# A change to a kernel

A Trainium2 kernel in Tile. Each change is traced through the code before it is run; then its result is given, and at the end why.

## The inputs

From the reference program:

~~~python
D_MODEL = 1024
BATCH = 1
SEQ = 1024
DEPTH = 1
PLE_DIM = 256
D_FF = 2816
HG_HEADS = 8
HG_DK = 128
HG_DV = 128
HG_WIDTH = HG_HEADS * HG_DK
HG_VWIDTH = HG_HEADS * HG_DV
CHUNK = 64
POOL_WINDOWS = (2, 4, 8, 16)
POOL_GROUPS = 4
POOL_CH = 128
POOL_WIDTH = POOL_GROUPS * POOL_CH
IN_SIZES = (HG_WIDTH, HG_WIDTH, HG_VWIDTH, HG_VWIDTH, POOL_WIDTH, D_MODEL, D_MODEL)
IN_COLS = HG_WIDTH * 2 + HG_VWIDTH * 2 + POOL_WIDTH + 2 * D_MODEL
EPS = 1e-6
kernel_name = "hybrid_hgrn2_pool_macaron_block"
_drawn_inputs = setup_inputs
def setup_inputs(seed: int = 0) -> dict:
    key = jax.random.key(seed)
    ks = jax.random.split(key, 26)
    L = DEPTH
    return {
        "x": jax.random.normal(ks[0], (BATCH, SEQ, D_MODEL), jnp.float32),
        "p": jax.random.normal(ks[1], (DEPTH, BATCH, SEQ, PLE_DIM), jnp.float32),
        "ffn1_norm": _gain(ks[2], (L, D_MODEL)),
        "ffn1_w1": _normal(ks[3], (L, D_MODEL, D_FF), D_MODEL),
        "ffn1_w3": _normal(ks[4], (L, D_MODEL, D_FF), D_MODEL),
        "ffn1_w2": _normal(ks[5], (L, D_FF, D_MODEL), D_FF),
        "mix_norm": _gain(ks[6], (L, D_MODEL)),
        "w_in": _normal(ks[7], (L, D_MODEL, IN_COLS), D_MODEL),
        "hgrn_lb": 0.1 * jax.random.normal(ks[8], (L + 1, HG_WIDTH), jnp.float32),
        "hgrn_onorm": _gain(ks[9], (L, HG_VWIDTH)),
        "w_branch_a": _normal(ks[10], (L, HG_VWIDTH, D_MODEL), HG_VWIDTH),
        "pool_w": _normal(ks[11], (L, POOL_GROUPS, POOL_CH, POOL_CH), POOL_CH),
        "pool_scale": _gain(ks[12], (L, POOL_WIDTH)),
        "w_branch_b": _normal(ks[13], (L, POOL_WIDTH, D_MODEL), POOL_WIDTH),
        "w_out": _normal(ks[14], (L, D_MODEL, D_MODEL), D_MODEL),
        "ffn2_norm": _gain(ks[15], (L, D_MODEL)),
        "ffn2_w1": _normal(ks[16], (L, D_MODEL, D_FF), D_MODEL),
        "ffn2_w3": _normal(ks[17], (L, D_MODEL, D_FF), D_MODEL),
        "ffn2_w2": _normal(ks[18], (L, D_FF, D_MODEL), D_FF),
        "ple_norm": _gain(ks[19], (L, D_MODEL)),
        "ple_w_gate": _normal(ks[20], (L, D_MODEL, D_MODEL), D_MODEL),
        "ple_w_proj": _normal(ks[21], (L, PLE_DIM, D_MODEL), PLE_DIM),
        "ple_post_norm": _gain(ks[22], (L, D_MODEL)),
        "final_norm": _gain(ks[23], (D_MODEL,)),
    }
def setup_inputs(seed=0):
    import zlib
    import numpy as np
    out = dict(_drawn_inputs(seed))
    spreads = {}
    factors = {'ffn1_norm': 6.679,
     'mix_norm': 4.826,
     'hgrn_lb': 8.0,
     'hgrn_onorm': 99.517,
     'pool_scale': 79.926,
     'ffn2_norm': 27.494,
     'ple_norm': 200.0,
     'ple_post_norm': 200.0,
     'final_norm': 24.628}
    for name, (base, spread) in spreads.items():
        noise = np.random.default_rng([zlib.crc32(name.encode()), seed]).standard_normal(out[name].shape)
        drawn = base * np.exp(spread * noise) if base else spread * noise
        out[name] = __import__('jax').numpy.asarray(drawn.astype(out[name].dtype))
    for name, factor in factors.items():
        out[name] = (out[name] * factor).astype(out[name].dtype)
    return out
~~~

## The kernel

This version passes the check below.

~~~python
from contextlib import ExitStack
import concourse.bass as bass
import concourse.tile as tile
from concourse import mybir
from concourse._compat import with_exitstack
from concourse.masks import make_identity
F32 = mybir.dt.float32
F32R = mybir.dt.float32r
BF16 = mybir.dt.bfloat16
U32 = mybir.dt.uint32
U16 = mybir.dt.uint16
AF = mybir.ActivationFunctionType
ALU = mybir.AluOpType
P = 128
T = 1024
D = 1024
NT = T // P
KC = D // P
FC = 22
FP = FC // 2
HEADS = 8
NG = 4
HALF = 512
EPS = 1e-6
LEVELS = (1, 2, 4, 8, 16, 32, 64)
WARM = 34
ROOM = {"a": (1024, 28), "w": (1024, 12), "q": (1024, 4), "u": (512, 8), "h": (512, 5)}
BANKS = {"pA": 3, "pB": 1, "pC": 1, "aux": 3}
L, R = slice(0, HALF), slice(HALF, 2 * HALF)
@with_exitstack
def hybrid_block(ctx: ExitStack, tc: tile.TileContext, a: dict, out: bass.AP):
    nc = tc.nc
    const = ctx.enter_context(tc.tile_pool(name="const", bufs=1))
    sb = ctx.enter_context(tc.tile_pool(name="sb", bufs=1))
    psum = ctx.enter_context(tc.tile_pool(name="psum", bufs=1, space=bass.MemoryType.PSUM))
    dram = ctx.enter_context(tc.tile_pool(name="dram", bufs=1, space=bass.MemoryType.DRAM))
    n_names = [0]
    def name(s):
        n_names[0] += 1
        return f"{s}_{n_names[0]}"
    def t_(tag, s, dt=F32):
        n, bufs = ROOM[tag]
        return sb.tile([P, n], dt, tag=tag, name=name(s), bufs=bufs)
    def bank(tag, s=None):
        return psum.tile([P, HALF], F32, tag=tag, name=name(s or tag), bufs=BANKS[tag])
    def small(s, shape, dt=F32):
        return const.tile(list(shape), dt, tag=s, name=s, bufs=1)
    def in_dram(s, n=HALF):
        return dram.tile([P, n], F32, name=name(s))
    def add(o, x, y):
        nc.vector.tensor_tensor(o, x, y, ALU.add)
    def sub(o, x, y):
        nc.vector.tensor_tensor(o, x, y, ALU.subtract)
    def mul(o, x, y):
        nc.vector.tensor_tensor(o, x, y, ALU.mult)
    def pool_add(o, x, y):
        nc.gpsimd.tensor_tensor(o, x, y, ALU.add)
    def pool_sub(o, x, y):
        nc.gpsimd.tensor_tensor(o, x, y, ALU.subtract)
    ident = small("ident", [P, P])
    make_identity(nc, ident)
    mhalf = small("mhalf", [P, NT])
    nc.vector.memset(mhalf, -0.5)
    masks = {}
    for h in LEVELS[:5]:
        n = 64 // h
        m = small(f"mask{h}", [P, n], BF16)
        nc.gpsimd.memset(m, 1.0)
        for sign, base in ((1, 0), (-1, h - 1)):
            nc.gpsimd.affine_select(
                out=m, in_=m, pattern=[[-sign * 2 * h, n]],
                compare_op=ALU.is_ge, fill=0.0, base=base, channel_multiplier=sign,
            )
        masks[h] = m
    invc = small("invc", [P, 16])
    for t in range(16):
        nc.gpsimd.memset(invc[:, t : t + 1], 1.0 / (t + 1))
    def split(src, hi, lo):
        nc.scalar.copy(hi, src)
        nc.vector.tensor_tensor(lo, src, hi.bitcast(F32), ALU.subtract)
    def hilo(src, tag, s):
        n = src.shape[1]
        hi, lo = t_(tag, s + "h", F32R)[:, :n], t_(tag, s + "l", F32R)[:, :n]
        split(src, hi, lo)
        return hi, lo
    def hilo_half(src, tag, s):
        t = t_(tag, s, F32R)
        n = src.shape[1]
        hi, lo = t[:, :n], t[:, HALF : HALF + n]
        split(src, hi, lo)
        return hi, lo
    def halves(hl, m=HALF):
        n = hl[1].shape[1] // m
        return [(hl[0][:, c], hl[1][:, c]) for c in (slice(i * m, (i + 1) * m) for i in range(n))]
    behind, latest = [None], [None]
    def load(dst, src, at_once=False):
        with ExitStack() as turn:
            if behind[0] is not None and not at_once:
                turn.enter_context(tc.issue_after(behind[0]))
            latest[0] = nc.sync.dma_start(out=dst, in_=src).ins
        return dst
    def store(dst, src):
        latest[0] = nc.sync.dma_start(out=dst, in_=src).ins
    def mm3(ps, ah, al, bh, bl, first, last):
        kw = {"skip_group_check": True}
        nc.tensor.matmul(ps, ah, bh, start=first, stop=False, **kw)
        nc.tensor.matmul(ps, ah, bl, start=False, stop=False, **kw)
        nc.tensor.matmul(ps, al, bh, start=False, stop=last, **kw)
    def chunks(t, n=4):
        return [t[:, c * P : (c + 1) * P] for c in range(n)]
    stat_n = [0]
    def rstd(rs, ss, n):
        nc.vector.tensor_scalar(rs, ss, 1.0 / n, EPS, ALU.mult, ALU.add)
        nc.gpsimd.tensor_tensor(rs, rs, mhalf[:, : rs.shape[1]], ALU.pow)
    def stat(s, n=1):
        return const.tile([P, n], F32, tag=f"{s}{n}", name=name(s), bufs=4)
    def gain_rows(ap, tag="w"):
        return load(t_(tag, "gain"), ap.partition_broadcast(P))
    gains = small("gains", [P, 4, KC])
    load(gains, a["gains"])
    nc.vector.tensor_scalar(gains, gains, float(D) ** 0.5, None, ALU.mult)
    ngains = small("ngains", [P, 3, KC])
    nc.vector.tensor_scalar(ngains, gains[:, :3, :], -1.0, None, ALU.mult)
    NAMES = ("B11", "B21", "B22", "T1", "T2", "T3", "N4")
    def act_first(act, b11, b21):
        tile_ = t_("a", "x0h", F32R), t_("a", "x0l", F32R)
        for c, b in ((L, b11), (R, b21)):
            split(b, tile_[0][:, c], tile_[1][:, c])
        one, two = halves(tile_)
        act["B11"].append(one)
        act["B21"].append(two)
    def act_second(act, b11, b21, p12, b22, g, ng):
        t1, t3 = t_("w", "t1"), t_("w", "t3")
        nc.vector.scalar_tensor_tensor(t1[:, L], p12, g, b11, ALU.mult, ALU.subtract)
        nc.vector.scalar_tensor_tensor(t3[:, L], p12, ng, b22, ALU.mult, ALU.add)
        sub(t1[:, R], b22, t1[:, L])
        sub(t3[:, R], b21, t1[:, R])
        for t, names in ((t1, ("T1", "T2")), (t3, ("T3", "N4"))):
            for n_, hl in zip(names, halves(hilo(t, "a", "x" + names[0]))):
                act[n_].append(hl)
    def new_act():
        return {n_: [] for n_ in NAMES}
    def normed_rows(x, ts):
        res = []
        for t in ts:
            xn = t_("a", "xn")
            ss, rs = stat("ss"), stat("rs")
            nc.scalar.activation(xn, x[t], AF.Square, accum_out=ss)
            nc.vector.tensor_scalar(rs, ss, D * EPS, None, ALU.add)
            nc.gpsimd.tensor_tensor(rs, rs, mhalf[:, :1], ALU.pow)
            nc.scalar.mul(xn, x[t], rs[:, 0:1])
            res.append(xn)
        return res
    def turned(xn, kc, tag="aux"):
        ps = bank(tag, "tr")
        for t in range(4):
            nc.tensor.transpose(ps[:, t * P : (t + 1) * P], xn[t][:, kc * P : (kc + 1) * P], ident)
        return ps
    pow_last = [None]
    def scales(x, ts, whole=False):
        diag = t_("h", "diag")
        for i, t in enumerate(ts):
            ss, rs = stat("ss", 2), stat("rs")
            if whole:
                sq = t_("w", "sq")
                nc.scalar.activation(sq, x[t], AF.Square, accum_out=ss[:, 0:1])
                nc.vector.tensor_scalar(rs, ss[:, 0:1], D * EPS, None, ALU.add)
            else:
                for k, c in ((1, R), (0, L)):
                    sq = t_("h", "sq")
                    nc.scalar.activation(sq, x[t][:, c], AF.Square, accum_out=ss[:, k : k + 1])
                nc.vector.tensor_scalar(rs, ss[:, 0:1], ss[:, 1:2], D * EPS, ALU.add, ALU.add)
            pow_last[0] = nc.gpsimd.tensor_tensor(rs, rs, mhalf[:, :1], ALU.pow).ins
            nc.vector.tensor_scalar(
                diag[:, i * P : (i + 1) * P], ident, rs[:, 0:1], None, ALU.mult
            )
        return diag
    def turned_by(x, ts, diag, kc, tag="aux"):
        ps = bank(tag, "tr")
        for i, t in enumerate(ts):
            c = slice(i * P, (i + 1) * P)
            nc.tensor.matmul(
                ps[:, c], x[t][:, kc * P : (kc + 1) * P], diag[:, c], start=True, stop=True
            )
        return ps
    def norm_act(x, which, tr="aux", beside=None):
        act = new_act()
        b1 = {}
        g = gains[:, which, :]
        ng = ngains[:, which, :]
        xn = []
        def rows():
            xn.extend([scales(x, range(4), True)] if beside else normed_rows(x, range(4)))
        def first():
            for kc in range(KC):
                ps = turned_by(x, range(4), xn[0], kc, tr) if beside else turned(xn, kc, tr)
                b1[kc] = t_(("u", "h")[kc >= 6], "b1")
                if beside and kc % 2:
                    nc.vector.tensor_scalar(b1[kc], ps, g[:, kc : kc + 1], None, ALU.mult)
                else:
                    nc.scalar.mul(b1[kc], ps, g[:, kc : kc + 1])
                if kc % 2:
                    act_first(act, b1[kc - 1], b1[kc])
        def second():
            ts = range(4, 8)
            diag = scales(x, ts)
            yield True
            b22 = []
            for kc in range(1, KC, 2):
                if kc % 4 == 1:
                    both = t_("q", "b22")
                    b22.extend((both[:, L], both[:, R]))
                nc.scalar.mul(b22[kc // 2], turned_by(x, ts, diag, kc), g[:, kc : kc + 1])
                act["B22"].append(hilo_half(b22[kc // 2], "a", "x3"))
            yield True
            for kc in range(0, KC, 2):
                p12 = turned_by(x, ts, diag, kc)
                act_second(act, b1[kc], b1[kc + 1], p12, b22[kc // 2], g[:, kc : kc + 1],
                           ng[:, kc : kc + 1])
                yield True
                if beside:
                    beside(kc)
        return act, rows, first, second
    SIDES = {
        1: ("A11", "B11"), 2: ("A12", "B21"), 3: ("S4", "B22"), 4: ("A22", "N4"),
        5: ("S1", "T1"), 6: ("S2", "T2"), 7: ("S3", "T3"),
    }
    waiting = []
    def flushed():
        while waiting:
            yield from waiting.pop(0)()
    def flush():
        for _ in flushed():
            pass
    def pair(wa, wb, act, tiles, on11, on22, on21, on12, lead=False, late=False,
             third=False, raws=(None, None, None)):
        c1, c2, c3 = tiles
        w = {}
        def product(i, ps, start):
            s, b = SIDES[i]
            hi, lo = w[s]
            for k in range(4):
                c = slice(k * P, (k + 1) * P)
                mm3(ps, hi[:, c], lo[:, c], *act[b][k], start and k == 0, k == 3)
                yield False
        def raw(src, s):
            return load(t_("w", s), src)
        def sums(ra, rb):
            s = t_("w", "s1")
            pool_add(s[:, L], rb[:, L], rb[:, R])
            pool_sub(s[:, R], s[:, L], ra[:, L])
            w["S1"], w["S2"] = halves(hilo(s, "w", "ws"))
            w["A22"] = hilo_half(rb[:, R], "w", "wd")
            pool_sub(rb[:, L], ra[:, L], rb[:, L])
            pool_sub(rb[:, R], ra[:, R], s[:, R])
            w["S3"], w["S4"] = halves(hilo(rb, "w", "wt"))
        if raws[2]:
            w["A11"], w["A12"] = raws[2]
        else:
            ra = raws[0] or raw(wa, "ra")
            w["A11"], w["A12"] = halves(hilo(ra, "a" if lead else "w", "wa"))
        yield True
        if not late:
            sums(ra, raws[1] or raw(wb, "rb"))
        yield True
        pa, pc = bank("pA"), bank("pC")
        for _ in zip(product(1, pa, True), product(2, pc, True)):
            yield False
            yield False
        nc.scalar.copy(c1, pc)
        add(c1, c1, pa)
        on11(c1)
        yield True
        if late:
            sums(raws[2] and raws[0] or raw(wa, "ra"), raws[1] or raw(wb, "rb"))
        yield True
        if third:
            pb = bank("pB")
            yield from product(3, pb, True)
            nc.scalar.copy(c2, pb)
            yield True
        yield from flushed()
        pb = bank("pB")
        yield from product(6, pa, False)
        if third:
            add(c2, c2, pa)
        else:
            nc.scalar.copy(c2, pa)
        yield from product(5, pb, True)
        yield from product(7, pa, False)
        nc.scalar.copy(c3, pa)
        add(c3, c3, pb)
        on22(c3)
        if third:
            add(c2, c2, pb)
        def rest():
            yield from product(4, pa, False)
            on21(pa)
            if not third:
                yield from product(3, pb, False)
                add(c2, c2, pb)
            on12(c2)
        waiting.append(rest)
    def steps(it, n=9):
        for end in it:
            n -= end
            if not n:
                return
    LEADS = 3
    starts, leads = [], []
    begun = []
    def run_pair(*args, raws=(None, None, None), **kw):
        if not starts:
            yield from pair(*args, **kw)
            return
        late = not begun or len(leads) == LEADS - 1
        third = bool(begun) and len(leads) < LEADS - 1
        leads.append(pair(*args, **kw, lead=True, late=late, third=third, raws=raws))
        if len(leads) < LEADS:
            return
        second = starts.pop()
        for it in leads:
            steps(it, 1)
        if not begun:
            begun.append(True)
            steps(leads[0], 2)
            steps(leads[1], 2)
            steps(second)
            steps(leads[2], 2)
            steps(leads[0], 1)
            while leads:
                steps(leads.pop(0))
            return
        steps(leads[0], 1)
        steps(second, 1)
        steps(leads[0], 2)
        steps(second, 1)
        with tc.issue_after(pow_last[0]):
            steps(leads[1], 1)
        steps(leads[1], 2)
        steps(second, 1)
        steps(leads[0], 1)
        steps(second, 1)
        steps(leads[2], 2)
        steps(second, 1)
        steps(second)
        steps(leads[1], 1)
        while leads:
            steps(leads.pop(0))
    ORDER = (1, 2, 5, 6, 3, 7, 4)
    TOK_TAGS = ("pA", "pA", "pA", "pB"), ("pC", "aux", "aux", "aux")
    def tok(items, lhs, rhs, read, between={}, ahead=2):
        banks = [None] * 4, [None] * 4
        def operands(of, i, qs):
            return sum((of(i, q) for q in (qs if isinstance(qs, tuple) else (qs,))), [])
        sides = {lhs: ([], 2), rhs: ([], ahead)}
        def trace(of, at):
            if at < len(items):
                sides[of][0].append(operands(of, *items[at]))
        for at in range(ahead):
            for of, (_, n) in sides.items():
                if at < n:
                    trace(of, at)
        for at, (i, q) in enumerate(items):
            for of, (_, n) in sides.items():
                trace(of, at + n)
            ls, rs = (made.pop(0) for made, _ in sides.values())
            line = int(i in (2, 5, 3))
            start = i in (1, 2, 5) and not any(i == p for p, _ in items[:at])
            last = not any(i == p for p, _ in items[at + 1 :])
            for j in range(4):
                if start:
                    banks[line][j] = bank(TOK_TAGS[line][j])
                ps = banks[line][j]
                c = slice(j * P, (j + 1) * P)
                for k, ((ah, al), (bh, bl)) in enumerate(zip(ls, rs)):
                    mm3(ps, ah[:, c], al[:, c], bh, bl, start and k == 0, last and k == len(ls) - 1)
                if last:
                    read(i, j, ps)
            if (i, q) in between:
                between[i, q]()
    def ffn_up(act, w1, w3, gs, after=None, raws={}):
        chunk = []
        def one(c):
            g, c3 = t_("q", "g"), t_("u", "c3")
            g1, g2 = g[:, L], g[:, R]
            def silu(t):
                nc.scalar.activation(t, t, AF.Silu)
            def on12(t):
                silu(t)
                mul(g2, g2, c3)
                chunk.append((g1, g2))
                if len(chunk) == 2:
                    sums(c // 2)
            steps(run_pair(
                w1[c], w3[c], act, (g1, g2, c3),
                silu, lambda t: None, lambda ps: mul(g1, g1, ps), on12,
                raws=raws.get(c, (None, None, None)),
            ))
        def sums(p):
            (a11, a21), (a12, a22) = chunk
            chunk.clear()
            s1, s2, s3, s4 = (t_("h", f"gs{i}") for i in range(4))
            add(s1, a21, a22)
            sub(s2, s1, a11)
            sub(s3, a11, a21)
            sub(s4, a12, s2)
            for n_, t in (
                ("A11", a11), ("A12", a12), ("A22", a22),
                ("S1", s1), ("S2", s2), ("S3", s3), ("S4", s4),
            ):
                c = slice((p % 2) * HALF, (p % 2 + 1) * HALF)
                store(gs[n_][p // 2][:, c], t)
        for c in range(FC):
            one(c)
            if after and c in after:
                after[c]()
        flush()
    QUARTERS = ("B11", "B12", "B21", "B22")
    def weight_sums(w, to, q, c):
        parts_too = len(to["T1"]) > 2
        b11, b12, b21, b22 = (
            load(t_("u" if parts_too else "h", "q" + n_), w[q][i][:, c])
            for i, n_ in enumerate(QUARTERS)
        )
        yield
        def out(n_, t):
            if not parts_too:
                store(to[n_][q][:, c], t)
                return
            hi = t_("h", "qh", F32R)
            nc.scalar.copy(hi, t)
            sub(t.bitcast(F32R), t, hi.bitcast(F32))
            store(to[n_][q][:, c], hi.bitcast(F32))
            store(to[n_][2 + q][:, c], t)
        t1 = t_("h", "qT1")
        sub(t1, b12, b11)
        sub(b12, b22, b12)
        sub(b22, b22, t1)
        out("T1", t1)
        out("T3", b12)
        if parts_too:
            yield
        sub(b21, b21, b22)
        out("T2", b22)
        out("N4", b21)
        yield
    def sums_of(w, to, at, apart=False):
        todo = {}
        for (q, c), n in zip([(q, c) for q in range(2) for c in (L, R)], at):
            go = weight_sums(w, to, q, c)
            for k in range(-1, 2) if apart else (0, 0):
                todo.setdefault(n + k, []).append(go)
        return {n: (lambda its=its: [next(it) for it in its]) for n, its in todo.items()}
    def ffn_down(x_src, w2, gs, first):
        x = [None] * NT
        there = {}
        def cols(q):
            return slice(0, HALF if q == 5 else 2 * HALF)
        def side(b, q):
            if (b, q) in there:
                return there[b, q]
            c = cols(q)
            if b in QUARTERS:
                t = load(t_("a", "r" + b)[:, c], w2[q][QUARTERS.index(b)][:, c])
            elif b == "T1":
                t = side("B11", q)
                sub(t, side("B12", q), t)
            elif b == "T2":
                t = t_("w", "t2")[:, c]
                sub(t, side("B22", q), side("T1", q))
            elif b == "T3":
                t = side("B12", q)
                sub(t, side("B22", q), t)
            there[b, q] = t
            return t
        def lhs(i, q):
            c = cols(q)
            s = load(t_("a", "gr")[:, c], gs[SIDES[i][0]][q][:, c])
            return halves(hilo(s, "a" if i in (7, 4) else "w", "g"))
        def rhs(i, q):
            b = SIDES[i][1]
            t = side(b, q)
            res = halves(hilo(t, "w", "w2"))
            if b == "T2":
                n4 = there["N4", q] = side("B21", q)
                sub(n4, n4, t)
            if (i, q) in ((1, 3), (2, 3)):
                for t in range(4 * i - 4, 4 * i):
                    x[t] = load(t_("q" if t < 4 else "a", "x"), x_src[t])
            return res
        def read(i, j, ps):
            for t, d in {
                1: ((j, L),), 2: ((j, L),), 6: ((j, R),), 5: ((4 + j, R),), 3: ((j, R),),
                7: ((4 + j, R),), 4: ((4 + j, L),),
            }[i]:
                xs = x[t][:, d]
                nc.vector.scalar_tensor_tensor(xs, ps, 0.5, xs, ALU.mult, ALU.add)
        rows, go = first
        tok([(i, q) for i in ORDER for q in range(6)][:-2] + [(4, (4, 5))], lhs, rhs, read,
            {(3, 5): lambda: rows(x), (7, 5): lambda: go(x)})
        return x
    lbr = small("lbr", [P, 2, HEADS])
    load(lbr, a["hgrn_lb"])
    lmax = small("lmax", [P, HEADS])
    nc.vector.tensor_tensor(lmax, lbr[:, 0, :], lbr[:, 1, :], ALU.max)
    for i in range(2):
        nc.vector.tensor_tensor(lbr[:, i, :], lbr[:, i, :], lmax, ALU.subtract)
    lex = lbr
    nc.scalar.activation(lex, lbr, AF.Exp)
    lsum = lmax
    add(lsum, lex[:, 0, :], lex[:, 1, :])
    nc.vector.reciprocal(lsum, lsum)
    lb = small("lb", [P, HEADS])
    mul(lb, lex[:, 0, :], lsum)
    lb1 = small("lb1", [P, HEADS])
    nc.vector.tensor_scalar(lb1, lb, -1.0, 1.0, ALU.mult, ALU.add)
    e_dram = [in_dram(f"e_dram{t}", D) for t in range(NT)]
    x_dram = [in_dram(f"x_dram{t}", D) for t in range(NT)]
    gs_dram = {n_: [in_dram(f"gs{n_}_{q}", D) for q in range(6)]
               for n_ in ("A11", "A12", "A22", "S1", "S2", "S3", "S4")}
    def two_halves(s, n):
        return [[in_dram(f"{s}{i}_{half}") for half in range(2)] for i in range(n)]
    v_dram, og_dram, o_dram = (two_halves(s, HEADS) for s in ("v_dram", "og_dram", "o_dram"))
    ga_dram, gb_dram, yb_dram, y_dram = (
        two_halves(s, KC) for s in ("ga_dram", "gb_dram", "yb_dram", "y_dram")
    )
    m_dram = two_halves("m_dram", NG)
    wo_dram, wg_dram = (
        {n_: [in_dram(f"{s}{n_}_{q}", D) for q in range(n)] for n_ in ("T1", "T2", "T3", "N4")}
        for s, n in (("wo", 2), ("wg", 4))
    )
    warm = sb.tile([P, HALF], BF16, tag="h", name="warm", bufs=ROOM["h"][1])
    nc.vector.memset(warm, 1.0)
    ps = bank("pA")
    for _ in range(WARM):
        nc.tensor.matmul(ps, warm[:, :P], warm, start=True, stop=True)
    pw_src = (
        a["p"].rearrange("k p t -> p k t"),
        a["ple_w_proj"].rearrange("(k p) d -> p k d", p=P),
    )
    def pw(j, i):
        r = t_("q", "pw")
        load(r.rearrange("p (k n) -> p k n", k=2), pw_src[j][:, :, i * HALF : (i + 1) * HALF])
        return r
    e_ss = small("e_ss", [P, NT, 2])
    def embed(ts):
        for t in ts:
            c = slice((t % 4) * P, (t % 4 + 1) * P)
            for d, b in enumerate(("pB", "aux")):
                ps = bank(b)
                for k in range(2):
                    (ph, pl), (wh, wl) = parts[2 + t // 4][k], parts[d][k]
                    mm3(ps, ph[:, c], pl[:, c], wh, wl, k == 0, k == 1)
                e = t_("u", "e")
                nc.scalar.copy(e, ps)
                store(e_dram[t][:, d * HALF : (d + 1) * HALF], e)
    parts, gp = [], []
    def norm_embed(t):
        if not gp:
            for c in (L, R):
                gp.append(load(t_("u", "gp"), a["ple_post_norm"][c].partition_broadcast(P)))
        es, sq = [], bank("aux", "sq")
        for d, c in enumerate((L, R)):
            es.append(load(t_("u", "e"), e_dram[t][:, c]))
            nc.scalar.activation(sq, es[d], AF.Square, accum_out=e_ss[:, t, d : d + 1])
        rs = stat("rs")
        add(rs, e_ss[:, t, 0:1], e_ss[:, t, 1:2])
        rstd(rs, rs, D)
        for d, c in enumerate((L, R)):
            nc.vector.scalar_tensor_tensor(
                es[d], es[d], rs[:, 0:1], gp[d], ALU.mult, ALU.mult
            )
            store(e_dram[t][:, c], es[d])
    w1, w3 = a["ffn1_w1"], a["ffn1_w3"]
    x = [load(t_("a", "x"), a["x"][t * P : (t + 1) * P, :]) for t in range(4)]
    ra = load(t_("w", "ra"), w1[0])
    x += [load(t_("a", "x"), a["x"][t * P : (t + 1) * P, :]) for t in range(4, NT)]
    parts_of = [(t, pw(j, i)) for j, i, t in ((1, 0, "w"), (1, 1, "w"), (0, 0, "a"), (0, 1, "w"))]
    raws = {c: (load(t_("a", "ra"), w1[c]), None, None) for c in (1, 2)}
    now = {0: range(2), 2: range(2, 6), 4: range(6, 8), 6: ()}
    act, rows_0, first, second = norm_act(x, 0, beside=lambda kc: embed(now[kc]))
    rows_0()
    raws[0] = ra, load(t_("w", "rb"), w3[0]), halves(hilo(ra, "a", "wa"))
    first()
    parts.extend(halves(hilo(r, t, "pw")) for t, r in parts_of)
    starts.append(second())
    ffn_up(act, w1, w3, gs_dram,
           {**{2 + t: (lambda t=t: norm_embed(t)) for t in range(NT)},
            **sums_of(a["w_out"], wo_dram, (10, 12, 14, 16))}, raws)
    mix = {}
    def to_next(which):
        def rows(x):
            mix["act"], rows, mix["first"], mix["second"] = norm_act(x, which)
            rows()
        def go(x):
            mix["first"]()
            for t in range(4):
                store(x_dram[t], x[t])
        return rows, go
    def rest_of(x):
        def second():
            yield from mix["second"]()
            for t in range(4, NT):
                store(x_dram[t], x[t])
        starts.append(second())
        return mix["act"]
    x = ffn_down([a["x"][t * P : (t + 1) * P, :] for t in range(NT)], a["ffn1_w2"], gs_dram,
                 to_next(1))
    act = rest_of(x)
    onorm = load(small("onorm", [P, HEADS]), a["hgrn_onorm"])
    pscale = load(small("pscale", [P, NG]), a["pool_scale"])
    w_in = a["w_in"]
    scores = [small(f"score{i}", [P, 4, P]) for i in range(2)]
    for s in scores:
        nc.vector.memset(s, 0.0)
    Q, F, V, OG, PU, GA, GB = 0, 8, 16, 24, 32, 36, 44
    heads = {}
    def qf_pair(h):
        qk, f = [t_("q", "qk") for _ in range(2)], [t_("u", "f") for _ in range(2)]
        heads[h] = qk, f
        made = set()
        def k_(half):
            if half in made:
                nc.scalar.activation(qk[half][:, R], f[half], AF.Copy, scale=-1.0, bias=1.0)
            made.add(half)
        def q_(half):
            def go(q):
                k = qk[half][:, R]
                nc.scalar.activation(k, q, AF.Sigmoid)
                mul(q, q, k)
                k_(half)
            return go
        def f_(half):
            def go(src):
                nc.scalar.activation(f[half], src, AF.Sigmoid)
                nc.vector.tensor_scalar(
                    f[half], f[half], lb1[:, h : h + 1], lb[:, h : h + 1], ALU.mult, ALU.add
                )
                k_(half)
            return go
        yield from run_pair(w_in[Q + h], w_in[F + h], act, (qk[0][:, L], qk[1][:, L], f[1]),
                 q_(0), f_(1), f_(0), q_(1))
    def out_pair(wa, wb, act_, done):
        c1, c2, c3, c4 = (t_("u", "o") for _ in range(4))
        yield from run_pair(
            wa, wb, act_, (c1, c2, c3),
            lambda s: done(0, 0, c1, c1), lambda s: done(1, 1, c3, c3),
            lambda ps: done(1, 0, c4, ps), lambda s: done(0, 1, c2, c2),
        )
    v_there = set()
    def v_pair(h):
        def done(i, half, t, src):
            if src is not t:
                nc.scalar.copy(t, src)
            store(v_dram[h + i][half], t)
            v_there.add((h + i, half))
        yield from out_pair(w_in[V + h], w_in[V + h + 1], act, done)
    og_there, og_last = set(), [None]
    def og_pair(h):
        def done(i, half, t, src):
            if src is not t:
                nc.scalar.activation(t, src, AF.Sigmoid)
                mul(t, t, src)
            else:
                s = t_("h", "sg")
                nc.scalar.activation(s, t, AF.Sigmoid)
                mul(t, t, s)
            store(og_dram[h + i][half], t)
            og_there.add((h + i, half))
        yield from out_pair(w_in[OG + h], w_in[OG + h + 1], act, done)
    def gate_pair(at, j, dst):
        def done(i, half, t, src):
            nc.scalar.activation(t, src, AF.Sigmoid)
            store(dst[j + i][half], t)
        yield from out_pair(w_in[at + j], w_in[at + j + 1], act, done)
    means, pooled = [], []
    def beside_means(it):
        for part in it:
            yield part
            while means and next(means[0], 0) == 0:
                means.pop(0)
        while means:
            for _ in means.pop(0):
                pass
    def pool_means(g, u):
        win = 2 << g
        cur, sh = u, 1
        while sh < win:
            both = t_("w", "pw")
            nxt = [both[:, L], both[:, R]]
            for half in range(2):
                c, n = cur[half], nxt[half]
                add(n[:, sh:], c[:, sh:], c[:, :-sh])
                if half == 0:
                    nc.vector.tensor_copy(n[:, :sh], c[:, :sh])
                else:
                    add(n[:, :sh], c[:, :sh], cur[0][:, HALF - sh :])
                yield
            cur = nxt
            sh *= 2
        mul(cur[0][:, :win], cur[0][:, :win], invc[:, :win])
        sub(u[0][:, :win], cur[0][:, :win], u[0][:, :win])
        for half in range(2):
            lo = 0 if half else win
            nc.vector.scalar_tensor_tensor(
                u[half][:, lo:], cur[half][:, lo:], 1.0 / win, u[half][:, lo:],
                ALU.mult, ALU.subtract,
            )
            yield
        pooled.append((g, u))
    def pool_maps():
        r = t_("h", "pwr")
        load(r.rearrange("p (g d) -> p g d", g=NG), a["pool_w"].rearrange("g c d -> c g d"))
        wh, wl = hilo_half(r, "w", "pwhl")
        todo = [(g, half, u[half]) for g, u in pooled for half in range(2)]
        pooled.clear()
        parts = [hilo_half(u, "w", "pb") for _, _, u in todo[:3]]
        for _ in range(5):
            yield False
        for i, (g, half, u) in enumerate(todo):
            gc = slice(g * P, (g + 1) * P)
            if i + 3 < len(todo):
                parts.append(hilo_half(todo[i + 3][2], "w", "pb"))
            ps = bank("aux")
            mm3(ps, wh[:, gc], wl[:, gc], *parts.pop(0), True, True)
            nc.scalar.mul(u, ps, pscale[:, g : g + 1])
            store(m_dram[g][half], u)
            yield False
    def pool_pair(g):
        got = {}
        def done(i, half, t, src):
            if src is not t:
                nc.scalar.copy(t, src)
            got[i, half] = t
            for k in range(2):
                if (k, 0) in got and (k, 1) in got:
                    means.append(pool_means(g + k, [got.pop((k, 0)), got.pop((k, 1))]))
        yield from out_pair(w_in[PU + g], w_in[PU + g + 1], act, done)
    states = {}
    decays = [lbr[:, i, :4] for i in range(2)]
    def view(t, offset, dims):
        return bass.AP(t.tensor, t.offset + offset, [list(t.ap[0])] + dims)
    def hgrn(h, half):
        qk, f = heads[h][0][half], heads[h][1][half]
        q, k = qk[:, L], qk[:, R]
        qc, kc = chunks(q), chunks(k)
        sc = scores[half]
        yield
        ps = bank("aux")
        for p_, k_, q_ in zip(chunks(ps), kc, qc):
            nc.tensor.matmul(p_, k_, q_, start=True, stop=True)
        mul(q, q, f)
        nc.vector.copy_predicated(
            sc, ident.bitcast(U32).unsqueeze(1).to_broadcast([P, 4, P]),
            ps.rearrange("p (c t) -> p c t", c=4),
        )
        tots = {1: f}
        tot = t_("h", "tot")
        for hh in LEVELS:
            yield
            n = 64 // hh
            ps = bank("aux").rearrange("p (c x) -> p c x", c=4)
            m = 64 if hh == 64 else P
            for c in range(4):
                right = qc[c].rearrange("p (a two h) -> p a two h", two=2, h=hh)[:, :, 1, :]
                nc.tensor.matmul(ps[:m, c, :64], kc[c][:, :m], right, start=True, stop=True)
            na = HALF // (2 * hh)
            both = view(qk, hh, [[HALF - hh, 2], [2 * hh, na], [1, hh]])
            by = view(tots[hh], 0, [[1, 2], [2, na], [0, hh]])
            mul(both, both, by)
            if hh < 32:
                s4 = sc.rearrange("p c (a two h) -> p c a two h", two=2, h=hh)[:, :, :, 1, :]
                nc.vector.copy_predicated(
                    s4,
                    masks[hh].bitcast(U16).unsqueeze(1).unsqueeze(3).to_broadcast([P, 4, n, hh]),
                    ps[:, :, :64].rearrange("p c (a h) -> p c a h", h=hh),
                )
            else:
                for a_ in range(n):
                    rows = slice(2 * hh * a_, 2 * hh * a_ + hh)
                    nc.scalar.copy(
                        sc[rows, :, 2 * hh * a_ + hh : 2 * hh * (a_ + 1)],
                        ps[rows, :, hh * a_ : hh * (a_ + 1)],
                    )
            at = HALF - HALF // hh
            pv = tots[hh].rearrange("p (a two) -> p a two", two=2)
            tots[2 * hh] = decays[half] if hh == 64 else tot[:, at : at + na]
            mul(tots[2 * hh], pv[:, :, 0], pv[:, :, 1])
            if hh == 4:
                assert (h, half) in v_there
                v = load(t_("h", "v"), v_dram[h][half], True)
        yield
        ps = bank("aux")
        for p_, v_ in zip(chunks(ps), chunks(v)):
            nc.tensor.transpose(p_, v_, ident)
        nc.scalar.copy(v, ps)
        vc = chunks(v)
        need = 4 - half
        yield
        ps = bank("aux")
        for p_, a_ in zip(chunks(ps)[:need], kc):
            nc.tensor.transpose(p_, a_, ident)
        nc.scalar.copy(k[:, : need * P], ps[:, : need * P])
        assert (h, half) in og_there
        og = load(t_("h", "og"), og_dram[h][half], True)
        og_last[0] = latest[0]
        yield
        ps = bank("aux")
        for p_, a_, b_ in zip(chunks(ps)[:need], kc, vc):
            nc.tensor.matmul(p_, a_, b_, start=True, stop=True)
        befores = []
        state = states.get(h)
        for c, (s_, p_) in enumerate(zip(chunks(f), chunks(ps))):
            befores.append(state)
            if c == need:
                break
            if state is None:
                nc.vector.tensor_copy(s_, p_)
            else:
                nc.vector.scalar_tensor_tensor(
                    s_, state, decays[half][:, c : c + 1], p_, ALU.mult, ALU.add
                )
            state = s_
        states[h] = state
        yield
        ps = bank("aux")
        for c, p_ in enumerate(chunks(ps)):
            s_ = befores[c]
            nc.tensor.matmul(p_, sc[:, c, :], vc[c], start=True, stop=s_ is None)
            if s_ is not None:
                nc.tensor.matmul(p_, qc[c], s_, start=False, stop=True)
        rs = const.tile([P, 4], F32, tag="rso", name=name("rso"), bufs=2)
        for c, (o_, p_) in enumerate(zip(qc, chunks(ps))):
            nc.scalar.activation(o_, p_, AF.Square, accum_out=rs[:, c : c + 1])
        rstd(rs, rs, P)
        nc.vector.tensor_tensor(
            q.rearrange("p (c t) -> p c t", c=4), ps.rearrange("p (c t) -> p c t", c=4),
            rs.unsqueeze(2).to_broadcast([P, 4, P]), ALU.mult,
        )
        def turn():
            ps = bank("aux")
            for p_, a_ in zip(chunks(ps), qc):
                nc.tensor.transpose(p_, a_, ident)
            nc.vector.scalar_tensor_tensor(og, ps, onorm[:, h : h + 1], og, ALU.mult, ALU.mult)
            store(o_dram[h][half], og)
        turns.append(turn)
    GROUPS = 12
    turns = []
    def head(h):
        two = [hgrn(h, half) for half in range(2)]
        for it in two:
            next(it)
        for i in range(GROUPS):
            for it in two:
                next(it, None)
            if i in (1, 2) and turns:
                turns.pop(0)()
            yield
    def among(its, groups, n):
        parts = (p for it in its for p in it if not p)
        done = 0
        for i, _ in enumerate(groups, 1):
            while done * GROUPS < i * n:
                next(parts, None)
                done += 1
        for k, _ in enumerate(parts):
            if k in (1, 4) and turns:
                turns.pop(0)()
    PAIR = 28
    def around(first, acts, *its):
        yield first
        next(acts)
        for it in its[:-1]:
            yield it
        next(acts)
        yield its[-1]
    more = {
        0: lambda: (pool_pair(0), beside_means(qf_pair(1)), pool_maps(),
                    gate_pair(GB, 0, gb_dram)),
        2: lambda: (pool_pair(2), beside_means(qf_pair(3)), pool_maps(),
                    gate_pair(GB, 2, gb_dram)),
        4: lambda: (qf_pair(5), gate_pair(GB, 4, gb_dram), gate_pair(GB, 6, gb_dram)),
        6: lambda: (qf_pair(7), gate_pair(GA, 0, ga_dram), gate_pair(GA, 2, ga_dram)),
        7: lambda: around(gate_pair(GA, 4, ga_dram), act_b(), gate_pair(GA, 6, ga_dram), flushed(),
                          branch_b(0)),
    }
    for it in (v_pair(0), qf_pair(0), og_pair(0)):
        steps(it)
    m_parts = []
    def act_b():
        behind[0] = latest[0]
        for g in range(NG):
            m = t_("q", "m")
            for half, c in enumerate((L, R)):
                load(m[:, c], m_dram[g][half])
            m_parts.append(halves(hilo(m, "a", "m")))
        m_last, behind[0] = latest[0], None
        yield True
        behind[0] = m_last
        yield True
    def branch_b(j):
        r = load(t_("w", "rw")[:, :HALF], a["w_branch_b"][j])
        wh, wl = hilo_half(r, "w", "wb")
        for half, cols in enumerate((L, R)):
            gb = load(t_("u", "gb"), gb_dram[j][half])
            ps = bank("pA", "yb")
            for i, g in enumerate((0, 2, 1, 3)):
                c = slice(i * P, (i + 1) * P)
                mm3(ps, wh[:, c], wl[:, c], *m_parts[g][half], i == 0, i == 3)
                yield False
            mul(gb, ps, gb)
            store(yb_dram[j][half], gb)
    with tc.manual_schedule(engines={nc.tensor.engine}):
        for h in range(HEADS):
            its = more[h]() if h in more else (v_pair(h + 1), qf_pair(h + 1), og_pair(h + 1))
            among(its, head(h), (66 if h == 7 else 3 * PAIR + 9 * (h in (0, 2))))
        while turns:
            turns.pop(0)()
    behind[0] = og_last[0]
    act_a = new_act()
    def load_act(i):
        b1, b2 = t_("q", "b1"), t_("q", "b2")
        for b, half in ((b1, 0), (b2, 1)):
            for c, at in ((L, 2 * i), (R, 2 * i + 1)):
                load(b[:, c], o_dram[at][half])
        b11, b21, b12, b22 = b1[:, L], b1[:, R], b2[:, L], b2[:, R]
        def put(names, hl):
            for n_, p in zip(names, halves(hl)):
                act_a[n_].append(p)
        put(("B11", "B21"), hilo(b1, "a", "x0"))
        act_a["B22"].append(hilo_half(b22, "a", "x3"))
        sub(b11, b12, b11)
        sub(b12, b22, b12)
        sub(b22, b22, b11)
        sub(b21, b21, b22)
        put(("T1", "N4"), hilo(b1, "a", "xT1"))
        put(("T3", "T2"), hilo(b2, "a", "xT3"))
    for j in range(1, KC):
        steps(branch_b(j))
        if j % 2:
            load_act(j // 2)
    behind[0] = latest[0]
    for j in range(0, KC, 2):
        def done(i, half, t, src, j=j):
            both = t_("q", "gy")
            ga = load(both[:, L], ga_dram[j + i][half])
            yb = load(both[:, R], yb_dram[j + i][half])
            mul(t, src, ga)
            add(t, t, yb)
            store(y_dram[j + i][half], t)
        steps(out_pair(a["w_branch_a"][j], a["w_branch_a"][j + 1], act_a, done))
    flush()
    def tok_sides(act_of, w, ws):
        f32 = {}
        def side(n_, q):
            if (n_, q) in f32:
                return f32[n_, q]
            if n_ in ("A11", "A12", "A21", "A22"):
                t = act_of(n_, q)
            elif n_ == "S3":
                t = side("A11", q)
                sub(t, t, side("A21", q))
            elif n_ == "S1":
                side("S3", q)
                t = side("A21", q)
                add(t, t, side("A22", q))
            elif n_ == "S2":
                t = t_("w", "s2")
                sub(t, side("A22", q), side("S3", q))
            elif n_ == "S4":
                t = side("A12", q)
                sub(t, t, side("S2", q))
            f32[n_, q] = t
            return t
        def lhs(i, q):
            n_ = SIDES[i][0]
            res = halves(hilo(side(n_, q), "a", "y"))
            if n_ == "S2":
                side("S4", q)
            return res
        def rhs(i, q):
            n_ = SIDES[i][1]
            src = w[q][QUARTERS.index(n_)] if n_ in QUARTERS else ws[n_][q]
            if n_ not in QUARTERS and len(ws[n_]) > 2:
                return halves([load(t_("w", "w" + n_), ws[n_][i]).bitcast(F32R)
                               for i in (q, 2 + q)])
            return halves(hilo(load(t_("a", "r" + n_), src), "w", "wo"))
        return lhs, rhs
    PLACES = {"A11": (0, 0), "A21": (0, 1), "A12": (1, 0), "A22": (1, 1)}
    def y_of(n_, q):
        odd, half = PLACES[n_]
        t = t_("a", "y")
        for i, c in enumerate((L, R)):
            load(t[:, c], y_dram[4 * q + 2 * i + odd][half])
        return t
    x = [None] * NT
    def read(i, j, ps):
        for t, d in {
            1: ((j, L),), 2: ((j, L),), 6: ((j, R),), 5: ((4 + j, R),), 3: ((j, R),),
            7: ((4 + j, R),), 4: ((4 + j, L),),
        }[i]:
            if x[t] is None:
                x[t] = load(t_("q" if t < 4 else "a", "x"), x_dram[t])
            add(x[t][:, d], ps, x[t][:, d])
    rows_2, go_2 = to_next(2)
    tok([(i, q) for q in range(2) for i in (1, 2)] + [(i, q) for i in ORDER[2:] for q in range(2)],
        *tok_sides(y_of, a["w_out"], wo_dram), read,
        {(3, 1): lambda: rows_2(x), (7, 1): lambda: go_2(x)}, 4)
    act = rest_of(x)
    behind[0] = None
    ffn_up(act, a["ffn2_w1"], a["ffn2_w3"], gs_dram,
           sums_of(a["ple_w_gate"], wg_dram, (6, 8, 10, 12), True))
    rows = {}
    def gate_rows(x):
        rows["xn"] = normed_rows(x, range(4))
    def turned_rows(x, half=0):
        ts = range(4 * half, 4 * half + 4)
        xn = scales(x, ts) if half else rows["xn"]
        names = ("A21", "A22") if half else ("A11", "A12")
        for q in range(2):
            for n_ in names:
                rows[n_, q] = t_("a", "b")
            for i, c in enumerate((L, R)):
                for odd, n_ in enumerate(names):
                    kc = 4 * q + 2 * i + odd
                    ps = turned_by(x, ts, xn, kc) if half else turned(xn, kc)
                    nc.scalar.mul(rows[n_, q][:, c], ps, gains[:, 3, kc : kc + 1])
    x = ffn_down(x_dram, a["ffn2_w2"], gs_dram, (gate_rows, turned_rows))
    gf = gain_rows(a["final_norm"], "a")
    nc.vector.tensor_scalar(gf, gf, float(D) ** 0.5, None, ALU.mult)
    ssf = e_ss
    n_done = [0] * NT
    kept = {}
    later = []
    def gate(t, d, src, s):
        c = (L, R)[d]
        xc = x[t][:, c]
        en = load(t_("h", "en"), e_dram[t][:, c])
        nc.scalar.activation(s, src, AF.Sigmoid)
        def add_on():
            mul(s, s, en)
            add(xc, xc, s)
            nc.scalar.activation(s, xc, AF.Square, accum_out=ssf[:, t, d : d + 1])
            n_done[t] += 1
            later.append(("last", final) if n_done[t] == 2 else ("gain", gained))
        def gained():
            first_of[t] = d
            mul(xc, xc, gf[:, c])
        def final():
            rs = stat("rs")
            nc.vector.tensor_scalar(
                rs, ssf[:, t, 0:1], ssf[:, t, 1:2], D * EPS, ALU.add, ALU.add
            )
            nc.gpsimd.tensor_tensor(rs, rs, mhalf[:, :1], ALU.pow)
            def normed():
                of = (L, R)[first_of[t]]
                nc.scalar.mul(x[t][:, of], x[t][:, of], rs[:, 0:1])
                nc.vector.scalar_tensor_tensor(xc, xc, rs[:, 0:1], gf[:, c], ALU.mult, ALU.mult)
                for c_ in (of, c):
                    store(out[t * P : (t + 1) * P, c_], x[t][:, c_])
            return normed
        return "new", add_on
    first_of = {}
    def go_on(new=None):
        todo = later[:]
        later[:] = [new] if new else []
        norms = [f() for kind, f in todo if kind == "last"]
        for kind, f in todo:
            if kind != "last":
                f()
        for f in norms:
            f()
    def read(i, j, ps):
        if i in (1, 6, 5):
            kept[i, j] = t_("u", "g")
            nc.scalar.copy(kept[i, j], ps)
            return
        if i == 4:
            new = gate(4 + j, 0, ps, t_("u", "g"))
        else:
            at, t, d = {2: (1, j, 0), 3: (6, j, 1), 7: (5, 4 + j, 1)}[i]
            g = kept.pop((at, j))
            add(g, g, ps)
            new = gate(t, d, g, g)
        if i == 3 and j == 0:
            order.enter_context(tc.manual_schedule(engines={nc.vector.engine, nc.scalar.engine}))
        go_on(new)
        if i == 2 and j == 3:
            while later:
                go_on()
    order = ExitStack()
    tok([(i, q) for i in ORDER[:4] for q in range(2)] + [(i, (0, 1)) for i in ORDER[4:]],
        *tok_sides(lambda n_, q: rows[n_, q], a["ple_w_gate"], wg_dram), read,
        {(1, 1): lambda: turned_rows(x, 1)}, 4)
    while later:
        go_on()
    order.close()
def layout(inputs):
    import numpy as np
    v = {k: np.asarray(x) for k, x in inputs.items()}
    def cols(w):
        k, c = w.shape
        w = w.reshape(k // (2 * P), 2, P, c // P, P)
        return w.transpose(3, 2, 1, 0, 4).reshape(c // P, P, k)
    def quarters(w):
        k = w.shape[0]
        w = w.reshape(k // (4 * P), 2, 2, P, 2, HALF)
        return w.transpose(0, 2, 4, 3, 1, 5).reshape(k // (4 * P), 4, P, 2 * HALF)
    def w2(w):
        w = np.concatenate([w, w[: 2 * P]]).reshape(6 * 4 * P, D)
        return quarters(w)
    r = {
        "x": v["x"][0],
        "p": v["p"][0, 0].T.reshape(2, P, T),
        "hgrn_lb": v["hgrn_lb"].reshape(2, HEADS, P).transpose(2, 0, 1),
        "hgrn_onorm": v["hgrn_onorm"][0].reshape(HEADS, P).T,
        "pool_scale": v["pool_scale"][0].reshape(NG, P).T,
        "pool_w": v["pool_w"][0],
        "w_in": cols(v["w_in"][0]),
        "w_branch_a": cols(v["w_branch_a"][0]),
        "w_branch_b": cols(v["w_branch_b"][0]),
        "w_out": quarters(v["w_out"][0]),
        "ple_w_gate": quarters(v["ple_w_gate"][0]),
        "ple_w_proj": v["ple_w_proj"][0],
        "final_norm": v["final_norm"],
    }
    for n in ("ffn1", "ffn2"):
        r[f"{n}_w1"] = cols(v[f"{n}_w1"][0])
        r[f"{n}_w3"] = cols(v[f"{n}_w3"][0])
        r[f"{n}_w2"] = w2(v[f"{n}_w2"][0])
    r["ple_post_norm"] = v["ple_post_norm"][0]
    norms = [v[n][0] for n in ("ffn1_norm", "mix_norm", "ffn2_norm", "ple_norm")]
    r["gains"] = np.stack(norms).reshape(4, KC, P).transpose(2, 0, 1)
    return {k: np.ascontiguousarray(x) for k, x in r.items()}
def kernel(**inputs):
    import concourse.bacc as bacc
    import numpy as np
    from concourse.bass_utils import run_bass_kernel_spmd
    arrays = layout(inputs)
    nc = bacc.Bacc("TRN2", target_bir_lowering=False, num_devices=1)
    aps = {
        k: nc.dram_tensor(
            f"in_{k}_dram", x.shape, mybir.dt.from_np(x.dtype), kind="ExternalInput"
        ).ap()
        for k, x in arrays.items()
    }
    out = nc.dram_tensor("out_0_dram", (T, D), mybir.dt.from_np(np.dtype("float32")), kind="ExternalOutput").ap()
    with tile.TileContext(nc) as tc:
        hybrid_block(tc, aps, out)
    r = run_bass_kernel_spmd(nc, [{f"in_{k}_dram": x for k, x in arrays.items()}], core_ids=[0])
    return r.results[0]["out_0_dram"].reshape(1, T, D)
~~~

## The check

Each version is built for the chip and then run in the instruction-level simulator with its race detector on. The run must end, and the outputs must be finite and agree with the reference within bounds. A version can fail by a data race, a semaphore race, a deadlock, NaN or inf, wrong values, a read of memory that it has not written, or a refusal by the build. The simulator fills memory that was never written with NaN and refuses most reads of bytes that still belong to an earlier tile. Tile gives a tile its slot at its first write; tiles of one tag take their slots in the order in which the code first writes them, while other ready work may be reordered; a deadlock over slots is found when the kernel is built.

## Change 1, to the kernel above

~~~diff
--- before.py
+++ after.py
@@ -225,7 +225,7 @@
         1: ("A11", "B11"), 2: ("A12", "B21"), 3: ("S4", "B22"), 4: ("A22", "N4"),
         5: ("S1", "T1"), 6: ("S2", "T2"), 7: ("S3", "T3"),
     }
-    waiting = []
+    waiting, pending = [], []
     def flushed():
         while waiting:
             yield from waiting.pop(0)()
@@ -262,6 +262,11 @@
         yield True
         if not late:
             sums(ra, raws[1] or raw(wb, "rb"))
+        if pending:
+            with tc.issue_after(latest[0]):
+                for _, go in [p for p in pending if not p[0]]:
+                    next(go)
+            pending[:] = [(n - 1, go) for n, go in pending if n]
         yield True
         pa, pc = bank("pA"), bank("pC")
         for _ in zip(product(1, pa, True), product(2, pc, True)):
@@ -446,12 +451,14 @@
         out("N4", b21)
         yield
     def sums_of(w, to, at, apart=False):
-        todo = {}
-        for (q, c), n in zip([(q, c) for q in range(2) for c in (L, R)], at):
-            go = weight_sums(w, to, q, c)
-            for k in range(-1, 2) if apart else (0, 0):
-                todo.setdefault(n + k, []).append(go)
-        return {n: (lambda its=its: [next(it) for it in its]) for n, its in todo.items()}
+        def begin(go):
+            with tc.issue_after(latest[0]):
+                next(go)
+            pending.append((1, go))
+            if apart:
+                pending.append((2, go))
+        todo = [weight_sums(w, to, q, c) for q in range(2) for c in (L, R)]
+        return {n: (lambda go=go: begin(go)) for n, go in zip(at, todo)}
     def ffn_down(x_src, w2, gs, first):
         x = [None] * NT
         there = {}
@@ -587,7 +594,7 @@
     starts.append(second())
     ffn_up(act, w1, w3, gs_dram,
            {**{2 + t: (lambda t=t: norm_embed(t)) for t in range(NT)},
-            **sums_of(a["w_out"], wo_dram, (10, 12, 14, 16))}, raws)
+            **sums_of(a["w_out"], wo_dram, (11, 13, 15, 17))}, raws)
     mix = {}
     def to_next(which):
         def rows(x):
@@ -1010,7 +1017,7 @@
     act = rest_of(x)
     behind[0] = None
     ffn_up(act, a["ffn2_w1"], a["ffn2_w3"], gs_dram,
-           sums_of(a["ple_w_gate"], wg_dram, (6, 8, 10, 12), True))
+           sums_of(a["ple_w_gate"], wg_dram, (5, 7, 9, 11), True))
     rows = {}
     def gate_rows(x):
         rows["xn"] = normed_rows(x, range(4))
~~~

### Trace

1. The hunks, in order.
- `waiting, pending = [], []`: a new list shared by all pairs.
- In `pair`, after `sums`: entries of `pending` with count 0 get `next(go)` under `tc.issue_after(latest[0])`; the others drop by one.
- `sums_of`: `begin(go)` runs the first part of `weight_sums` (four loads), then appends `(1, go)` and, with `apart`, `(2, go)`. Tags touched: `h` or `u`, and also `h` for `qT1` and `qh`.
- First `ffn_up`: places (10, 12, 14, 16) become (11, 13, 15, 17).
- Second `ffn_up`: places (6, 8, 10, 12) become (5, 7, 9, 11).

2. New names. `begin` is called after `one(c)`, when `latest[0]` already holds a DMA, so `issue_after` has a real instruction. `pending` is defined in the enclosing function before any pair runs. Both closures see the same list, and `pending[:] =` mutates it in place. `go=go` binds each generator. Nothing fails on names.

3. What does `issue_after` order? It adds edges only for instructions on the engine of `latest[0]`, the sync queue. In the second part of `weight_sums` these are the stores; the subtractions on the vector engine get no edge. The edge points back to an earlier traced DMA, so it makes no cycle by itself.

4. When does the second part run in the first `ffn_up`? `after[11]` calls `begin`, which appends `(1, go)`. In pair 12 the test `if not p[0]` selects nothing, and the entry becomes `(0, go)`. In pair 13 the entry is selected and `next(go)` runs the sums. So the four loaded tiles live from the end of pair 11 to the early part of pair 13, with all of pair 12's products and its flush in between.

5. Which tag holds them? `parts_too = len(to["T1"]) > 2`; `wo_dram["T1"]` is made with `n = 2`, so it is False, and the loads use `t_("h", "q" + n_)`. `ROOM["h"]` is `(512, 5)`: five slots. Four are held by `qB11`, `qB12`, `qB21` and `qB22`; one is left.

6. In the old code the two `next` calls came together at the same place (`for k in ... (0, 0)`), so the code order was four loads and then `qT1`: five `h` tiles in five slots, with nothing between. That count fits exactly, and only because nothing intervened.

7. Question: does another `h` tile get its first write between the end of pair 11 and pair 13? In pair 12, after `on11` and before product 6, stands `yield from flushed()`. It runs `rest` of pair 11, which ends with `on12(c2)`. That callback does `chunk.append((g1, g2))` and, when `len(chunk) == 2`, calls `sums(c // 2)`.

8. Parity of `chunk`. The callbacks come in order of c: 0 and 1 complete a chunk, then 2 and 3, and so on. The three lead pairs put their `rest` on `waiting` in the same order, so parity is unchanged. The callback of c = 10 runs in pair 11 and leaves one entry; the callback of c = 11 runs in pair 12 and makes two. So `sums(5)` runs in pair 12, exactly inside the interval.

9. What does `sums(5)` take? `s1, s2, s3, s4 = (t_("h", f"gs{i}") for i in range(4))`. First writes in code order are: `qB11`, `qB12`, `qB21`, `qB22` (begin), `gs0`, `gs1`, `gs2`, `gs3` (pair 12), `qT1` (pair 13).
- `add(s1, a21, a22)`: `gs0` takes the fifth slot, once earlier `h` users have gone.
- `sub(s2, s1, a11)`: `gs1` needs a slot and reads `s1`, so `gs0` cannot be released before this instruction.
- The four quarter tiles are released only after their accessors: `sub(t1, b12, b11)` reads B12 and B11; `sub(b12, b22, b12)`, `sub(b22, b22, t1)` and `sub(b21, b21, b22)` follow, with their stores.

10. Can any quarter be freed early by reordering? B11's last reader writes `t1`, which is `qT1`, an `h` tile first written after `gs1`, `gs2` and `gs3`. First writes of one tag keep code order, so `qT1` cannot overtake `gs1`. B12 is also read by that same instruction, and the in-place write to `b12` must follow that read. B22's next change uses `t1`, and B21's needs the changed B22. So no quarter is free before `qT1` exists, `qT1` waits for `gs1`, and `gs1` waits for a quarter. This is a closed cycle.

11. Could the loads be delayed until after the `gs` tiles? They are first written before `gs0` in the code, so the same order rule puts them first. The cycle does not depend on timing.

12. The remaining places of the first call (13, 15, 17) have the same parity: callbacks of c = 13, 15 and 17 run in pairs 14, 16 and 18, each before the sums in pairs 15, 17 and 19. The same cycle would occur there.

13. The second `ffn_up`: `wg_dram` has `n = 4`, so the quarters use tag `u`, eight slots. After c = 5 four are loaded; the first sums run in pair 7, the last in pair 8. Between them come one `c3` per pair. After c = 7, four new loads meet B21, B22 and `c3` of pair 7: seven of eight. The `h` tiles there (`qT1`, `qh`) are made and stored within one step, so `sums` does not straddle them. `c3` of pair 8 is first written late in its pair, after the pending step. No cycle appears.

14. PSUM banks and matmul flags are untouched, and semaphores are Tile's. The only finding is the slot cycle of steps 4 to 10, in the first `ffn_up`, certain on every schedule. Five slots exist as such, so it is not a lack of space but a wait that never ends, which the build is expected to find. The forecast is a deadlock over tag `h`, between `gs1` and `qT1`.

Verdict before the run: it deadlocks (chance of passing: 4 in 100).

### Result

The version deadlocked.

~~~text
DeadlockException: Deadlock detected!
Tile gr_778_3895 (needed by I-3896, InstDMACopy from kernel.py::100) is waiting for a slot of tag 'a' of pool 'sb' (bufs=28); all of that tag's slots are held by x0h_239_447, x0h_245_467, x0h_251_487, x0h_257_507, x0l_240_448, x0l_246_468, x0l_252_488, x0l_258_508, x3_300_645, x3_302_654, x3_305_664, x3_307_673, xT1h_311_687, xT1h_326_746, xT1h_349_845, xT1h_364_904, xT1l_312_688, xT1l_327_747, xT1l_350_846, xT1l_365_905, xT3h_313_691, xT3h_328_750, xT3h_351_849, xT3h_366_908, xT3l_314_692, xT3l_329_751, xT3l_352_850, xT3l_367_909.
Tile gs1_603_2571 (needed by I-2575, InstTensorTensor from kernel.py::53) is waiting for a slot of tag 'h' of pool 'sb' (bufs=5); all of that tag's slots are held by gs0_602_2570, qB11_584_2479, qB12_585_2481, qB21_586_2483, qB22_587_2485.
Tile g_627_2765 (needed by I-2817, InstTensorCopy from kernel.py::275) is waiting for a slot of tag 'q' of pool 'sb' (bufs=4); all of that tag's slots are held by g_550_2218, g_569_2356, g_588_2487, g_607_2625.
Tile pC_660_2939 (needed by I-2943, InstMatmult from kernel.py::106) is waiting for a slot of tag 'pC' of pool 'psum' (bufs=1); all of that tag's slots are held by pC_640_2792.
Tile wd_655_2920 (needed by I-2921, InstTensorCopy from kernel.py::79) is waiting for a slot of tag 'w' of pool 'sb' (bufs=12); all of that tag's slots are held by ra_648_2905, rb_651_2911, s1_652_2913, wah_649_2907, wal_650_2908, wd_636_2782, wsh_634_2778, wsh_653_2916, wsl_635_2779, wsl_654_2917, wth_637_2787, wtl_638_2788.
Tile pB_661_2995 (needed by I-3009, InstMatmult from kernel.py::106) is waiting for a slot of tag 'pB' of pool 'psum' (bufs=1); all of that tag's slots are held by pB_645_2863.
If the tiles on a line above must be live at the same time, raise bufs= for their tag or give some of them another tag.
  line 1156, in kernel: with tile.TileContext(nc) as tc:
~~~

## Trying a fix

Steps 7 to 10 found this: `gs1_603` waits for tag `h`, whose five slots hold `gs0_602` and quarters `qB11_584` to `qB22_587`. Odd places put `sums(5)` between loads and subtractions. A repair must supply even places, where each `pending` step precedes the next `gs` tiles.

~~~diff
--- before.py
+++ after.py
@@ -595,5 +595,5 @@
     ffn_up(act, w1, w3, gs_dram,
            {**{2 + t: (lambda t=t: norm_embed(t)) for t in range(NT)},
-            **sums_of(a["w_out"], wo_dram, (11, 13, 15, 17))}, raws)
+            **sums_of(a["w_out"], wo_dram, (10, 12, 14, 16))}, raws)
     mix = {}
     def to_next(which):
~~~

Loads now follow pair 10, whose flush has already traced `sums(4)`. The flush of pair 11 leaves one chunk, and pair 12 traces `qT1` before its flush calls `sums(5)`. Four quarters and `qT1` fill the five `h` slots with no `gs` tile between them; places 12, 14 and 16 repeat this. The remaining risk is a hidden fault in the second call, but its quarters use `u` and count at most seven of eight slots. Chance of passing: 91 in 100.

The patched version passed the check.

The pass confirms that even places in the first call remove the slot cycle. The second call's odd places ran in the same check and passed. The patch cures the fault for the check. It takes back only the first call's shift by one pair; the delayed sums and their `issue_after` edges stay. No run tested another hunk alone, and the patched version was not run on a chip. The try's "A repair must supply even places" is too strict: another repair can do if it keeps the cycle from closing and still fits in SBUF, and the message itself offers more slots for the tag or another tag for some of the tiles. Neither of those was run.

## Why change 1 failed

The deciding rule is the check's: tiles of one tag are first written in code order, so a full tag deadlocks when its holders can be released only after a later tile of that tag. Before the change both `next` calls stood at one place, `(0, 0)`, so no `gs` tile came between the quarters and `qT1`, and five `h` slots were enough.

On a chip. The build stops while the instructions are being ordered, so no program exists and nothing reaches a chip.

The trace in hindsight. The forecast was right. Steps 7 to 10 decided it, by placing `sums(5)` between the loads and `qT1`.

Step 4 is false in "with all of pair 12's products and its flush in between": five of the seven products (1, 2, 6, 5, 7) lie in between. Products 4 and 3 are in `rest`, which runs at pair 13's flush, after the pending sums. The argument does not depend on this.

The result bears out step 10: no quarter was released early. The further cycles of step 12 were not run, since the build stopped at the first; the patched version's even places do not have them. Step 13 found no cycle in the second call at its odd places, and the patched version passed with those places unchanged.

To carry over. When a change stretches a generator's tiles from one call site over a later pair, list every first write of the same tag in the stretch, deferred callbacks and their parity included, and count them against the tag's slots in code order.
